# A change to a kernel

A Trainium2 kernel in Tile. Each change is traced through the code before it is run; then its result is given, and at the end why.

## The inputs

From the reference program:

~~~python
D_MODEL = 1024
BATCH = 1
SEQ = 1024
DEPTH = 1
MEM_LEN = 256
HD = 64
SB_HEADS = 8
FOX_HEADS = 8
MEM_HEADS = 4
MEM_HD = 128
D_SB = SB_HEADS * HD
D_FOX = FOX_HEADS * HD
D_MEM = MEM_HEADS * MEM_HD
N_BRANCH = 3
D_FF = 4 * D_MODEL
BLOCK_Q = 128
EPS = 1e-6
NEG_INF = -1e30
SPLITS = (D_SB, D_SB, D_SB, D_FOX, D_FOX, D_FOX, FOX_HEADS, D_MEM, N_BRANCH * D_MODEL)
D_IN = sum(SPLITS)
kernel_name = "hybrid_stickbreak_fox_memory_block"
_drawn_inputs = setup_inputs
def setup_inputs(seed: int = 0) -> dict:
    key = jax.random.key(seed)
    ks = jax.random.split(key, 20)
    def w(k, shape, fan_in):
        return jax.random.normal(k, shape, jnp.float32) * fan_in ** -0.5
    def gain(k, shape):
        return 1.0 + 0.02 * jax.random.normal(k, shape, jnp.float32)
    L = DEPTH
    return {
        "x": jax.random.normal(ks[0], (BATCH, SEQ, D_MODEL), jnp.float32),
        "mem": jax.random.normal(ks[1], (BATCH, MEM_LEN, D_MODEL), jnp.float32),
        "g_mix_norm": gain(ks[2], (L, D_MODEL)),
        "g_mem_norm": gain(ks[3], (L, D_MODEL)),
        "w_in": w(ks[4], (L, D_MODEL, D_IN), D_MODEL),
        "b_forget": 3.0 + 0.5 * jax.random.normal(ks[5], (L, FOX_HEADS), jnp.float32),
        "g_fox_q": gain(ks[6], (L, HD)),
        "g_fox_k": gain(ks[7], (L, HD)),
        "g_mem_q": gain(ks[8], (L, MEM_HD)),
        "g_mem_k": gain(ks[9], (L, MEM_HD)),
        "w_mem_kv": w(ks[10], (L, D_MODEL, 2 * D_MEM), D_MODEL),
        "w_branch_sb": w(ks[11], (L, D_SB, D_MODEL), D_SB),
        "w_branch_fox": w(ks[12], (L, D_FOX, D_MODEL), D_FOX),
        "w_branch_mem": w(ks[13], (L, D_MEM, D_MODEL), D_MEM),
        "w_out": w(ks[14], (L, D_MODEL, D_MODEL), D_MODEL),
        "g_mlp_norm": gain(ks[15], (L, D_MODEL)),
        "w_ff_up": w(ks[16], (L, D_MODEL, D_FF), D_MODEL),
        "w_ff_down": w(ks[17], (L, D_FF, D_MODEL), D_FF),
    }
def setup_inputs(seed=0):
    import zlib
    import numpy as np
    out = dict(_drawn_inputs(seed))
    spreads = {}
    factors = {'g_mix_norm': 5.439,
     'g_mem_norm': 8.0,
     'g_fox_q': 8.0,
     'g_fox_k': 8.0,
     'g_mem_q': 8.0,
     'g_mem_k': 8.0,
     'g_mlp_norm': 9.261}
    for name, (base, spread) in spreads.items():
        noise = np.random.default_rng([zlib.crc32(name.encode()), seed]).standard_normal(out[name].shape)
        drawn = base * np.exp(spread * noise) if base else spread * noise
        out[name] = __import__('jax').numpy.asarray(drawn.astype(out[name].dtype))
    for name, factor in factors.items():
        out[name] = (out[name] * factor).astype(out[name].dtype)
    return out
~~~

## The kernel

This version passes the check below. Parts that the changes do not touch are left out, as marked.

~~~python
from contextlib import ExitStack
import numpy as np
import concourse.bacc as _bacc
import concourse.bass as bass
import concourse.tile as tile
from concourse import mybir
from concourse.bass_utils import run_bass_kernel_spmd as _run
from concourse.masks import make_identity
from concourse._compat import with_exitstack
F32 = mybir.dt.float32
F32R = mybir.dt.float32r
I32 = mybir.dt.int32
AF = mybir.ActivationFunctionType
ALU = mybir.AluOpType
AX = mybir.AxisListType
P = 128
S = 1024
D = 1024
KD = D // P
ST = S // P
MEM = 256
HD = 64
DFF = 4096
EPS = 1e-6
NEG = -1e30
WS = 4 * 264
C_SBQ, C_SBK, C_SBV = 0, 512, 1024
C_FXQ, C_FXK, C_FXV = 1536, 2048, 2560
C_F, C_MQ, C_G = 3072, 3080, 3592
def f32(ap):
    return ap.bitcast(F32)
# ... lines 32 to 52 left out
):
    nc = tc.nc
    uid = [0]
    def nm(s):
        uid[0] += 1
        return f"{s}{uid[0]}"
    class Pool:
        def __init__(self, name, side=None, **tags):
            self.tags = tags
            self.cm = tc.tile_pool(name=name, bufs=1, reuse_waits="tile",
                                   **({"side": side} if side else {}))
            self.p = self.cm.__enter__()
        def t(self, tag, shape, dt=F32):
            return self.p.tile(shape, dt, tag=tag, name=nm(tag), bufs=self.tags[tag])
        def close(self):
            self.cm.__exit__(None, None, None)
    C = Pool("c", st=24, st16=8, ss=4)
    dram = ctx.enter_context(tc.tile_pool(name="dram", bufs=1, space=bass.MemoryType.DRAM))
    psum = ctx.enter_context(tc.tile_pool(name="ps", bufs=1, space=bass.MemoryType.PSUM))
    PSB = {"pp": 2, "sc": 3, "tr": 2, "pv": 1}
    def bank(tag):
        return psum.tile([P, 512], F32, tag=tag, name=nm(tag), bufs=PSB[tag])
    flip = [0]
    ROT = ("pp", "sc", "sc", "pp", "sc")
    def mmbank():
        flip[0] += 1
        return bank(ROT[flip[0] % 5])
    ident = C.p.tile([P, P], F32, tag="ident", name="ident")
    make_identity(nc, ident)
    tri = C.p.tile([P, P], F32, tag="tri", name="tri")
    nc.gpsimd.memset(tri, 0.0)
    nc.gpsimd.affine_select(out=tri, in_=tri, pattern=[[-1, P]], compare_op=ALU.is_ge,
                            fill=NEG, base=0, channel_multiplier=1)
    sm = C.p.tile([P, 8], F32, tag="sm", name="sm")
    zero, one = sm[:, 0:1], sm[:, 1:2]
    nc.vector.memset(zero, 0.0)
    nc.vector.memset(one, 1.0)
    gq2, gk2, gmq, gmk, bfg = (sm[:, i:i + 1] for i in range(2, 7))
    for h in range(2):
        nc.sync.dma_start(gq2[h * HD:(h + 1) * HD], g_fq)
        nc.sync.dma_start(gk2[h * HD:(h + 1) * HD], g_fk)
    nc.sync.dma_start(gmq, g_mq)
    nc.sync.dma_start(gmk, g_mk)
    nc.sync.dma_start(bfg[:8], b_forget)
    nc.vector.tensor_scalar(gq2, gq2, HD ** -0.5, None, ALU.mult)
    nc.vector.tensor_scalar(gmq, gmq, P ** -0.5, None, ALU.mult)
    o_scr = [dram.tile([512, S], F32, name=f"o_scr{b}", tag=f"o_scr{b}") for b in range(3)]
    gate_scr = dram.tile([3 * D, S], F32, name="gate_scr", tag="gate_scr")
    fq_scr = dram.tile([8, 4, S], F32, name="fq_scr", tag="fq_scr")
    fk_scr = dram.tile([8, 4, S], F32, name="fk_scr", tag="fk_scr")
    def stat(n, dt=F32):
        return (C.t("st", [P, 2], dt) if n <= 2 else C.t("st16", [P, 16], dt))[:, :n]
    def rsqrt(ss, n, inv):
        v = stat(n)
        nc.vector.tensor_scalar(v, ss, inv, EPS, ALU.mult, ALU.add)
        y0 = stat(n, I32)
        nc.vector.tensor_scalar(y0, v.bitcast(I32), -0.5, 1597463007.0, ALU.mult, ALU.add)
        y = y0.bitcast(F32)
        for _ in range(3):
            a = stat(n)
            nc.vector.scalar_tensor_tensor(a, y, -0.5, y, ALU.mult, ALU.mult)
            nc.vector.tensor_tensor(a, a, v, ALU.mult)
            y2 = stat(n)
            nc.vector.scalar_tensor_tensor(y2, a, 1.5, y, ALU.add, ALU.mult)
            y = y2
        return y
    def load_w(pieces, kk, n, pool=None):
        pool = pool or W
        raw = W.t("raw", [P, WS])[:, :kk * n].rearrange("p (k n) -> p k n", n=n)
        for off, src in pieces:
            m = src.shape[1]
            nc.sync.dma_start(raw[:, :, off:off + m], src.rearrange("(k p) n -> p k n", p=P))
        hi = pool.t("whi", [P, WS], F32R)[:, :kk * n].rearrange("p (k n) -> p k n", n=n)
        lo = pool.t("wlo", [P, WS], F32R)[:, :kk * n].rearrange("p (k n) -> p k n", n=n)
        nc.scalar.activation(hi, raw, AF.Copy)
        nc.vector.tensor_tensor(lo, raw, f32(hi), ALU.subtract)
        return hi, lo
    def mm3(ps, pairs):
        n = len(pairs)
        for i, ((lh, ll), (rh, rl)) in enumerate(pairs):
            nc.tensor.matmul(ps, lh, rh, start=(i == 0), stop=False)
            nc.tensor.matmul(ps, lh, rl, start=False, stop=False)
            nc.tensor.matmul(ps, ll, rh, start=False, stop=(i == n - 1))
    def normed_T(xt, gb, hi, lo, c0, scratch):
        ss = stat(1)
        xs = scratch()
        nc.scalar.activation(xs, xt, AF.Square, accum_out=ss)
        r = rsqrt(ss, 1, 1.0 / D)
        nc.vector.scalar_tensor_tensor(xs, xt, r, gb, ALU.mult, ALU.mult)
        for k4 in range(2):
            tr = bank("tr")
            for j in range(4):
                k = 4 * k4 + j
                nc.tensor.transpose(tr[:, j * P:(j + 1) * P], xs[:, k * P:(k + 1) * P], ident)
            tr4 = tr.rearrange("p (k s) -> p k s", s=P)
            h_ = hi[:, 4 * k4:4 * k4 + 4, c0:c0 + P]
            nc.scalar.activation(h_, tr4, AF.Copy)
            nc.vector.tensor_tensor(lo[:, 4 * k4:4 * k4 + 4, c0:c0 + P], tr4, f32(h_), ALU.subtract)
    def g_broadcast(pool, tag, g):
        gb = pool.t(tag, [P, D])
        nc.sync.dma_start(gb, g.partition_broadcast(P))
        return gb
    H = Pool("h", side="right", hi=1, lo=1)
    W = Pool("w", raw=2, whi=3, wlo=3)
    A = Pool("a", v=2, pth=3, ptl=2, e=3, r=2, o=3)
    N = Pool("n0", gb=2, xt=3, xs=3)
    hTh = H.t("hi", [P, KD, S], F32R)
    hTl = H.t("lo", [P, KD, S], F32R)
    vt = A.t("v", [P, 4096], F32R)
    mhh = vt[:, :2048].rearrange("p (k s) -> p k s", k=KD)
    mhl = vt[:, 2048:].rearrange("p (k s) -> p k s", k=KD)
    gb = g_broadcast(N, "gb", g_memn)
    for m in range(2):
        mt = N.t("xt", [P, D])
        nc.sync.dma_start(mt, mem[m * P:(m + 1) * P, :])
        normed_T(mt, gb, mhh, mhl, m * P, lambda: N.t("xs", [P, D]))
    gb = g_broadcast(N, "gb", g_mix)
    for s in range(ST):
        xt = N.t("xt", [P, D])
        nc.sync.dma_start(xt, x[s * P:(s + 1) * P, :])
        normed_T(xt, gb, hTh, hTl, s * P, lambda: N.t("xs", [P, D]))
    N.close()
    B = Pool("b", q=4, q2=4, k1=6, k2=6)
    vt = A.t("v", [P, 4096], F32R)
    mkh = vt[:, 0:1024].rearrange("p (h m) -> p h m", h=4)
    mkl = vt[:, 1024:2048].rearrange("p (h m) -> p h m", h=4)
    mvh = vt[:, 2048:3072].rearrange("p (j e) -> p j e", j=2)
    mvl = vt[:, 3072:4096].rearrange("p (j e) -> p j e", j=2)
    def head_stats(ps, ss, hd):
        sq = A.t("o", [P, 512])[:, :256]
        nc.scalar.activation(sq, ps, AF.Square)
        nc.vector.tensor_reduce(ss, sq.rearrange("p (h d) -> p h d", d=hd), AX.X, ALU.add)
    def natural(w2, hh, hl, s, n=256):
        ps = bank("pp")[:, :n]
        mm3(ps, [((hh[:, k, s * P:(s + 1) * P], hl[:, k, s * P:(s + 1) * P]),
                  (w2[k // 4][0][:, k % 4, :], w2[k // 4][1][:, k % 4, :])) for k in range(KD)])
        return ps
    def halves(w, cols):
        res = []
        for h in range(2):
            rows = slice(h * 512, (h + 1) * 512)
            pieces, off = [], 0
            for c0, n in cols:
                pieces.append((off, w[rows, c0:c0 + n]))
                off += n
            res.append(load_w(pieces, 4, off))
        return res
    for c in range(2):
        w2 = halves(w_kv, [(c * 256, 256)])
        raw = A.t("e", [P, D])[:, :512].rearrange("p (m d) -> p m d", m=2)
        ss = stat(4)
        for m in range(2):
            ps = natural(w2, mhh, mhl, m)
            nc.vector.tensor_copy(raw[:, m, :], ps)
            head_stats(ps, ss[:, 2 * m:2 * m + 2], P)
        r = rsqrt(ss, 4, 1.0 / P)
        raw4 = raw.rearrange("p m (h d) -> p (m h) d", h=2)
        nc.vector.tensor_tensor(raw4, raw4, r.unsqueeze(2).to_broadcast([P, 4, P]), ALU.mult)
        tr = bank("tr")
        for h in range(2):
            for m in range(2):
                nc.tensor.transpose(tr[:, (2 * h + m) * P:(2 * h + m + 1) * P],
                                    raw[:, m, h * P:(h + 1) * P], ident)
        dh = vt[:, 512 * c:512 * c + 512]
        dl = vt[:, 1024 + 512 * c:1024 + 512 * c + 512]
        nc.scalar.activation(dh, tr, AF.Copy, scale=gmk)
        nc.vector.scalar_tensor_tensor(dl, tr, gmk, f32(dh), ALU.mult, ALU.subtract)
    for c in range(2):
        w2 = halves(w_kv, [(512 + c * 256, 256)])
        for m in range(2):
            ps = natural(w2, mhh, mhl, m)
            dh = mvh[:, m, c * 256:(c + 1) * 256]
            nc.scalar.activation(dh, ps, AF.Copy)
            nc.vector.tensor_tensor(mvl[:, m, c * 256:(c + 1) * 256], ps, f32(dh), ALU.subtract)
    def mem_attention(h, half, qh, ql):
        pt_ = A.t("e", [P, D])
        pr = pt_.rearrange("p (t m) -> p t m", m=MEM)
        l = stat(4)
        for t2 in range(2):
            sc = bank("sc")
            for j in range(2):
                t = 2 * t2 + j
                mm3(sc[:, j * MEM:(j + 1) * MEM],
                    [((qh[:, t * P:(t + 1) * P], ql[:, t * P:(t + 1) * P]), (mkh[:, h, :], mkl[:, h, :]))])
            mx = stat(2)
            nc.vector.tensor_reduce(mx, sc.rearrange("p (t m) -> p t m", m=MEM), AX.X, ALU.max)
            nc.vector.tensor_scalar(mx, mx, -1.0, None, ALU.mult)
            for j in range(2):
                t = 2 * t2 + j
                nc.scalar.activation(pr[:, t, :], sc[:, j * MEM:(j + 1) * MEM], AF.Exp,
                                     bias=mx[:, j:j + 1], accum_out=l[:, t:t + 1])
        rl = stat(4)
        nc.vector.reciprocal(rl, l)
        for t in range(4):
            nc.vector.tensor_scalar(pr[:, t, :], pr[:, t, :], rl[:, t:t + 1], None, ALU.mult)
        pv = bank("pv")
        pairs = []
        for j in range(2):
            tr = bank("tr")
            for t in range(4):
                nc.tensor.transpose(tr[:, t * P:(t + 1) * P], pr[:, t, j * P:(j + 1) * P], ident)
            ph = A.t("pth", [P, 512], F32R)
            pl = A.t("ptl", [P, 512], F32R)
            nc.scalar.activation(ph, tr, AF.Copy)
            nc.vector.tensor_tensor(pl, tr, f32(ph), ALU.subtract)
            pairs.append(((mvh[:, j, h * P:(h + 1) * P], mvl[:, j, h * P:(h + 1) * P]), (ph, pl)))
        mm3(pv, pairs)
        ot = A.t("o", [P, 512])
        nc.scalar.activation(ot, pv, AF.Copy)
        nc.sync.dma_start(o_scr[2][h * P:(h + 1) * P, half * 512:(half + 1) * 512], ot)
    def mem_queries():
        for c in range(2):
            w2 = halves(w_in, [(C_MQ + c * 256, 256)])
            for half in range(2):
                raw = A.t("r", [P, D]).rearrange("p (t d) -> p t d", t=4)
                ss = stat(8)
                for t in range(4):
                    ps = natural(w2, hTh, hTl, 4 * half + t)
                    nc.vector.tensor_copy(raw[:, t, :], ps)
                    head_stats(ps, ss[:, 2 * t:2 * t + 2], P)
                r = rsqrt(ss, 8, 1.0 / P)
                raw8 = raw.rearrange("p t (h d) -> p (t h) d", h=2)
                nc.vector.tensor_tensor(raw8, raw8, r.unsqueeze(2).to_broadcast([P, 8, P]), ALU.mult)
                qs = []
                for h in range(2):
                    tr = bank("tr")
                    for t in range(4):
                        nc.tensor.transpose(tr[:, t * P:(t + 1) * P], raw[:, t, h * P:(h + 1) * P], ident)
                    qh = B.t("q", [P, 512], F32R)
                    ql = B.t("q2", [P, 512], F32R)
                    nc.scalar.activation(qh, tr, AF.Copy, scale=gmq)
                    nc.vector.scalar_tensor_tensor(ql, tr, gmq, f32(qh), ALU.mult, ALU.subtract)
                    qs.append((2 * c + h, half, qh, ql))
                yield qs
    def transposed(w, hh, hl, half):
        ps = bank("pp")
        mm3(ps, [((w[0][:, k, :], w[1][:, k, :]),
                  (hh[:, k, half * 512:half * 512 + 512], hl[:, k, half * 512:half * 512 + 512]))
                 for k in range(KD)])
        return ps
    def values(c0, extra=None):
        vt = A.t("v", [P, 4096], F32R).rearrange("p (s h d) -> p s h d", s=ST, h=4)
        w2 = halves(w_in, [(c0, 256 + (8 if extra is not None else 0))])
        for s in range(ST):
            ps = natural(w2, hTh, hTl, s, 264 if extra is not None else 256)
            p4 = ps[:, :256].rearrange("p (h d) -> p h d", h=4)
            nc.scalar.activation(vt[:, s, :, 0:HD], p4, AF.Copy)
            nc.vector.tensor_tensor(vt[:, s, :, HD:P], p4, f32(vt[:, s, :, 0:HD]), ALU.subtract)
            if extra is not None:
                nc.vector.tensor_copy(extra[:, s * 8:(s + 1) * 8], ps[:, 256:264])
            yield vt
    def causal_pv(h4, vt, g, es, ob, oc):
        pv = bank("pv")[:, :256]
        js = list(range(2 * g + 1, -1, -1))
        for b in range(g + 1):
            tr = bank("tr")
            ph = A.t("pth", [P, 512], F32R)
            pl = A.t("ptl", [P, 512], F32R)
            lo_c = 0
            for jj in range(2):
                j = js[2 * b + jj]
                for a in range(2):
                    if j > 2 * g + a:
                        nc.gpsimd.memset(f32(ph[:, 0:P]), 0.0)
                        nc.gpsimd.memset(f32(pl[:, 0:P]), 0.0)
                        lo_c = P
                        continue
                    nc.tensor.transpose(tr[:, jj * 256 + a * P:jj * 256 + (a + 1) * P],
                                        es[a][:, j * P:(j + 1) * P], ident)
            nc.scalar.activation(ph[:, lo_c:], tr[:, lo_c:], AF.Copy)
            nc.vector.tensor_tensor(pl[:, lo_c:], tr[:, lo_c:], f32(ph[:, lo_c:]), ALU.subtract)
            for jj in range(2):
                j = js[2 * b + jj]
                for i, p in enumerate((ph, pl)):
                    nc.tensor.matmul(pv, vt[:, j, h4, :], p[:, jj * 256:(jj + 1) * 256],
                                     start=(b == 0 and jj == 0 and i == 0),
                                     stop=(b == g and jj == 1 and i == 1))
        o = ob[:HD, oc:oc + 256]
        nc.scalar.activation(o, pv[HD:P, :], AF.Copy)
        nc.vector.tensor_tensor(o, o, pv[0:HD, :], ALU.add)
    def chunks(i):
        res, n = [], P * (i + 1)
        for c in range(0, n, 512):
            m = min(512, n - c)
            res.append((c, max(m, 256), m))
        return res
# ... lines 339 to 348 left out
                nc.tensor.matmul(sc, q, h["k1"][ci][:, :m], start=True, stop=False)
                nc.tensor.matmul(sc, q, h["k2"][ci][:, :m], start=False, stop=True)
# ... lines 351 to 361 left out
    def fox_scores(h, g):
        es = []
        for a in range(2):
# ... lines 365 to 367 left out
            q = h["q"][i // 4][:, (i % 4) * P:(i % 4 + 1) * P]
            q2 = h["q2"][i // 4][:68, (i % 4) * P:(i % 4 + 1) * P]
            ch = chunks(i)
            mx, l, scs = stat(2), stat(2), []
            for ci, (c, m, u) in enumerate(ch):
                sc = bank("sc")[:, :m]
                nc.tensor.matmul(sc, q, h["k1"][ci][:, :m], start=True, stop=False)
                nc.tensor.matmul(sc, q2, h["k2"][ci][:68, :m], start=False, stop=True)
                if c + u == n:
                    dg = sc[:, u - P:u]
                    nc.vector.tensor_tensor(dg, dg, tri, ALU.add)
                nc.vector.tensor_reduce(mx[:, ci:ci + 1], sc[:, :u], AX.X, ALU.max)
                scs.append(sc)
            nx = stat(1)
            if len(ch) == 2:
                nc.vector.tensor_tensor(nx, mx[:, 0:1], mx[:, 1:2], ALU.max)
                nc.vector.tensor_scalar(nx, nx, -1.0, None, ALU.mult)
            else:
                nc.vector.tensor_scalar(nx, mx[:, 0:1], -1.0, None, ALU.mult)
            for ci, (c, m, u) in enumerate(ch):
                nc.scalar.activation(e[:, c:c + u], scs[ci][:, :u], AF.Exp, bias=nx,
                                     accum_out=l[:, ci:ci + 1])
# ... lines 390 to 398 left out
    def new_heads(keys):
        return [{k: [None, None] for k in keys} for _ in range(2)]
    def sb_proj(p, heads):
        w = load_w([(0, w_in[:, C_SBQ + p * P:C_SBQ + (p + 1) * P])], 8, P)
        for half in range(2):
            ps = transposed(w, hTh, hTl, half)
            for b in range(2):
                q = heads[b]["q"][half] = B.t("q", [P, 512], F32R)
                src = ps[b * HD:(b + 1) * HD, :]
                nc.scalar.activation(q[:HD], src, AF.Copy)
                nc.vector.tensor_tensor(q[HD:], src, f32(q[:HD]), ALU.subtract)
        yield
        w = load_w([(0, w_in[:, C_SBK + p * P:C_SBK + (p + 1) * P])], 8, P)
        for half in range(2):
            ps = transposed(w, hTh, hTl, half)
            for b in range(2):
                k1 = heads[b]["k1"][half] = B.t("k1", [P, 512], F32R)
                k2 = heads[b]["k2"][half] = B.t("k2", [P, 512], F32R)
                src = ps[b * HD:(b + 1) * HD, :]
                nc.scalar.activation(k1[:HD], src, AF.Copy)
                nc.scalar.activation(k1[HD:], src, AF.Copy)
                nc.vector.tensor_tensor(k2[:HD], src, f32(k1[:HD]), ALU.subtract)
                nc.vector.tensor_tensor(k2[HD:], src, f32(k1[:HD]), ALU.subtract)
        yield
    def fox_proj(p, heads):
        w2 = halves(w_in, [(C_FXQ + p * P, P), (C_FXK + p * P, P)])
        for half in range(2):
            raw = A.t("r", [P, D]).rearrange("p (t d) -> p t d", t=4)
            ss = C.t("ss", [P, 16])
            for t in range(4):
                ps = natural(w2, hTh, hTl, 4 * half + t)
                nc.scalar.activation(raw[:, t, :], ps, AF.Copy)
                head_stats(ps, ss[:, 4 * t:4 * t + 4], HD)
                if t < 3:
                    yield
            r = rsqrt(ss, 16, 1.0 / HD)
            raw16 = raw.rearrange("p t (h d) -> p (t h) d", h=4)
            nc.vector.tensor_tensor(raw16, raw16, r.unsqueeze(2).to_broadcast([P, 16, HD]), ALU.mult)
            trs = []
            for qk in range(2):
                tr = bank("tr")
                for t in range(4):
                    nc.tensor.transpose(tr[:, t * P:(t + 1) * P], raw[:, t, qk * P:(qk + 1) * P], ident)
                g_ = (gq2, gk2)[qk]
                for b in range(2):
                    hs = slice(b * HD, (b + 1) * HD)
                    cols = slice(half * 512, half * 512 + 512)
                    src = tr[hs, :]
                    if qk == 0:
                        q = heads[b]["q"][half] = B.t("q", [P, 512], F32R)
                        q2 = heads[b]["q2"][half] = B.t("q2", [P, 512], F32R)
                        nc.sync.dma_start(f32(q2[HD:HD + 4, :]), fq_scr[2 * p + b, :, cols])
                        nc.scalar.activation(q[:HD], src, AF.Copy, scale=g_[hs])
                        nc.scalar.activation(q2[:HD], src, AF.Copy, scale=g_[hs])
                        nc.vector.scalar_tensor_tensor(q[HD:], src, g_[hs], f32(q[:HD]),
                                                       ALU.mult, ALU.subtract)
                    else:
                        k1 = heads[b]["k1"][half] = B.t("k1", [P, 512], F32R)
                        k2 = heads[b]["k2"][half] = B.t("k2", [P, 512], F32R)
                        nc.sync.dma_start(f32(k2[HD:HD + 4, :]), fk_scr[2 * p + b, :, cols])
                        nc.scalar.activation(k1[:HD], src, AF.Copy, scale=g_[hs])
                        nc.scalar.activation(k1[HD:], src, AF.Copy, scale=g_[hs])
                        nc.vector.scalar_tensor_tensor(k2[:HD], src, g_[hs], f32(k1[:HD]),
                                                       ALU.mult, ALU.subtract)
            yield
    def gates(b, func):
        for n in range(b * KD, (b + 1) * KD):
            w = load_w([(0, w_in[:, C_G + n * P:C_G + (n + 1) * P])], 8, P)
            for half in range(2):
                ps = transposed(w, hTh, hTl, half)
                gt = A.t("o", [P, 512])
                nc.scalar.activation(gt, ps, func)
                nc.sync.dma_start(gate_scr[n * P:(n + 1) * P, half * 512:(half + 1) * 512], gt)
            yield
    def forget_rows(fn):
        y = A.t("r", [P, D])[:8]
        for half in range(2):
            ps = bank("pp")
            for t in range(4):
                s = 4 * half + t
                nc.tensor.transpose(ps[:8, t * P:(t + 1) * P], fn[:, s * 8:(s + 1) * 8], ident)
            nc.vector.tensor_scalar(y[:, half * 512:half * 512 + 512], ps[:8, :], bfg[:8], None, ALU.add)
        e = A.t("r", [P, D])[:8]
        nc.vector.scalar_tensor_tensor(e, y, -1.0, y, ALU.mult, ALU.min)
        nc.scalar.activation(e, e, AF.Exp)
        nc.scalar.activation(e, e, AF.Ln, bias=one[:8])
        nc.vector.scalar_tensor_tensor(y, y, 0.0, e, ALU.min, ALU.subtract)
        nc.vector.tensor_tensor_scan(out=y, data0=y, data1=zero[:8].to_broadcast([8, S]), initial=0.0,
                                     op0=ALU.add, op1=ALU.add)
        for half in range(2):
            cols = slice(half * 512, half * 512 + 512)
            yh = y[:, cols]
            for sgn, dst, r0, o0 in ((1.0, fq_scr, 0, 2), (-1.0, fk_scr, 2, 0)):
                fh = A.t("pth", [P, 512], F32R)[:8]
                fl = A.t("ptl", [P, 512], F32R)[:8]
                nc.scalar.activation(fh, yh, AF.Copy, scale=sgn)
                nc.vector.scalar_tensor_tensor(fl, yh, sgn, f32(fh), ALU.mult, ALU.subtract)
                nc.sync.dma_start(dst[:, r0, cols], f32(fh))
                nc.sync.dma_start(dst[:, r0 + 1, cols], f32(fl))
                on = A.t("pth", [P, 512], F32R)[:8]
                nc.gpsimd.memset(f32(on), 1.0)
                nc.sync.dma_start(dst[:, o0, cols], f32(on))
                nc.sync.dma_start(dst[:, o0 + 1, cols], f32(on))
    class Fill:
        def __init__(self):
            self.q = []
        def add(self, gen, n):
            self.q.append([gen, n])
        def left(self):
            return sum(n for _, n in self.q)
        def step(self, n):
            while n > 0 and self.q:
                try:
                    next(self.q[0][0])
                    self.q[0][1] -= 1
                    n -= 1
                except StopIteration:
                    self.q.pop(0)
        def drain(self):
            while self.q:
                self.step(1)
    def attend(scores, heads, vt, hbase, scr, fills):
        seq = [(b, g) for b in range(2) for g in range(4)]
        es = scores(heads[0], 0)
        ob = None
        for n, (b, g) in enumerate(seq):
            nxt = scores(heads[seq[n + 1][0]], seq[n + 1][1]) if n + 1 < len(seq) else None
            fills(n)
            if g % 2 == 0:
                ob = A.t("o", [P, 512])
            causal_pv((hbase + b) % 4, vt, g, es, ob, (g % 2) * 256)
            if g % 2 == 1:
                r0 = (hbase + b) * HD
                nc.sync.dma_start(scr[r0:r0 + HD, (g // 2) * 512:(g // 2) * 512 + 512], ob[:HD, :])
            es = nxt
    def run(gen):
        last = None
        for last in gen:
            pass
        return last
    holder = {}
    def values_to(key, c0, extra=None):
        for vt in values(c0, extra):
            holder[key] = vt
            yield
    fox_order = (2, 3, 0, 1)
    fn = C.p.tile([P, 64], F32, tag="fn", name="fn")
    heads = new_heads(("q", "k1", "k2"))
    prev = []
    for qs in mem_queries():
# ... lines 549 to 552 left out
    for q_ in prev:
        mem_attention(*q_)
    run(values_to("sb0", C_SBV))
    gate_fill = Fill()
    gate_fill.add(gates(2, AF.Sigmoid), 8)
    gate_fill.add(gates(0, AF.Sigmoid), 8)
    for p in range(4):
        nh = new_heads(("q", "q2", "k1", "k2"))
        late = Fill()
        if p < 3:
            late.add(sb_proj(p + 1, nh), 2)
        else:
            late.add(fox_proj(fox_order[0], nh), 8)
        def fills(n, p=p, late=late):
            if n % 2 == 0:
                gate_fill.step(1)
            if p == 1 and n == 5:
                run(values_to("sb1", C_SBV + 256))
            if p == 3 and n == 1:
                run(values_to("fx1", C_FXV + 256, fn))
                forget_rows(fn)
            if n >= 4:
                late.step((n % 2) if p < 3 else 2)
        attend(sb_scores, heads, holder["sb0" if p < 2 else "sb1"], 2 * p, o_scr[0], fills)
        late.drain()
        heads = nh
    gate_fill.drain()
    order = ((2, 2), (0, 0), (1, 1))
    def branch(bi, gpool, gtag, ttag):
        b, sc_ = order[bi]
        os_ = [None] * 4
        ks = (2, 3, 0, 1)
        for k in ks:
            raw = W.t("raw", [P, WS])[:, :S]
            nc.sync.dma_start(raw, o_scr[sc_][k * P:(k + 1) * P, :])
            oh, ol = O.t("oh", [P, S], F32R), O.t("ol", [P, S], F32R)
            nc.scalar.activation(oh, raw, AF.Copy)
            nc.vector.tensor_tensor(ol, raw, f32(oh), ALU.subtract)
            os_[k] = (oh, ol)
        for d2 in range(4):
            w = load_w([(0, w_br[b][:, d2 * 256:(d2 + 1) * 256])], 4, 256)
            for dd in range(2):
                d = 2 * d2 + dd
                gt = gpool.t(gtag, [P, S])
                nc.sync.dma_start(gt, gate_scr[b * D + d * P:b * D + (d + 1) * P, :])
                if b == 1:
                    nc.scalar.activation(gt, gt, AF.Sigmoid)
                for half in range(2):
                    cols = slice(half * 512, half * 512 + 512)
                    ps = bank("pp") if bi < 2 else mmbank()
                    mm3(ps, [((w[0][:, k, dd * P:(dd + 1) * P], w[1][:, k, dd * P:(dd + 1) * P]),
                              (os_[k][0][:, cols], os_[k][1][:, cols])) for k in ks])
                    a_ = acc[d][:, cols]
                    if bi == 0:
                        nc.vector.tensor_tensor(a_, ps, gt[:, cols], ALU.mult)
                        continue
                    tm = gpool.t(ttag, [P, 512])
                    nc.vector.tensor_tensor(tm, ps, gt[:, cols], ALU.mult)
                    nc.vector.tensor_tensor(a_, a_, tm, ALU.add)
                    if bi == 2:
                        nc.scalar.activation(mh[:, d, cols], a_, AF.Copy)
                        nc.vector.tensor_tensor(ml[:, d, cols], a_, f32(mh[:, d, cols]), ALU.subtract)
            yield
    gate_fill.add(gates(1, AF.Copy), 8)
    for n_, p in enumerate(fox_order):
        nh = new_heads(("q", "q2", "k1", "k2"))
        late = Fill()
        if n_ < 3:
            late.add(fox_proj(fox_order[n_ + 1], nh), 8)
        else:
            gate_fill.drain()
            H.close()
            X = Pool("x", side="right", x=8)
            O = Pool("o", side="right", oh=4, ol=4)
            acc = [X.t("x", [P, S]) for _ in range(KD)]
            late.add(branch(0, A, "r", "o"), 4)
            late.add(branch(1, A, "r", "o"), 4)
        def fills(n, n_=n_, late=late):
            if n_ == 0 and n == 1:
                run(values_to("fx0", C_FXV))
            if n_ < 3:
                if n in (0, 2, 3):
                    gate_fill.step(1)
                if n >= 4:
                    late.step(2)
            else:
                late.step(1)
        attend(fox_scores, heads, holder["fx0" if p < 2 else "fx1"], 2 * p, o_scr[1], fills)
        late.drain()
        heads = nh
    B.close()
    A.close()
    M = Pool("m", h=1, l=1)
    G = Pool("g", gt=3, tmp=2)
    mh = M.t("h", [P, KD, S], F32R)
    ml = M.t("l", [P, KD, S], F32R)
    run(branch(2, G, "gt", "tmp"))
    G.close()
    O.close()
    H2 = Pool("h2", side="right", hi=1, lo=1)
    N = Pool("n", gb=1, xs=1)
    h2h, h2l = H2.t("hi", [P, KD, S], F32R), H2.t("lo", [P, KD, S], F32R)
    gb = g_broadcast(N, "gb", g_mlp)
    xm = []
    for s in range(ST):
        t = X.t("x", [P, D])
        nc.sync.dma_start(t, x[s * P:(s + 1) * P, :])
        xm.append(t)
    for c in range(4):
        w2 = halves(w_out, [(c * 256, 256)])
        for s in range(ST):
            ps = mmbank()[:, :256]
            ts_ = slice(s * P, (s + 1) * P)
            mm3(ps, [((mh[:, k, ts_], ml[:, k, ts_]),
                      (w2[k // 4][0][:, k % 4, :], w2[k // 4][1][:, k % 4, :])) for k in range(KD)])
            a_ = xm[s][:, c * 256:(c + 1) * 256]
            nc.vector.tensor_tensor(a_, a_, ps, ALU.add)
            if c == 3:
                normed_T(xm[s], gb, h2h, h2l, s * P, lambda: N.t("xs", [P, D]))
    N.close()
    M.close()
    U = Pool("u", uh=6, ul=6, t=4, whi=2, wlo=2)
    NF = DFF // P
    us = [None] * NF
    def up(f):
        w = load_w([(0, w_up[:, f * P:(f + 1) * P])], 8, P)
        uh, ul = U.t("uh", [P, S], F32R), U.t("ul", [P, S], F32R)
        for half in range(2):
            cols = slice(half * 512, half * 512 + 512)
            ps = mmbank()
            mm3(ps, [((w[0][:, k, :], w[1][:, k, :]), (h2h[:, k, cols], h2l[:, k, cols]))
# ... lines 684 to 691 left out
        cs = slice(ch * 512, ch * 512 + 512)
        w2 = [load_w([(0, w_down[(4 * fc + 2 * j) * P:(4 * fc + 2 * j + 2) * P, cs])], 2, 512, U)
              for j in range(2)]
# ... lines 695 to 703 left out
    NC_ = NF // 4
# ... lines 705 to 722 left out
def kernel(x, mem, g_mix_norm, g_mem_norm, w_in, b_forget, g_fox_q, g_fox_k, g_mem_q, g_mem_k,
# ... lines 724 to 733 left out
    aps = {k: nc.dram_tensor(k, v.shape, F32, kind="ExternalInput").ap() for k, v in arrays.items()}
    out = nc.dram_tensor("out_0_dram", (S, D), F32, kind="ExternalOutput").ap()
# ... lines 736 to 744 left out
~~~

## The check

Each version is built for the chip and then run in the instruction-level simulator with its race detector on. The run must end, and the outputs must be finite and agree with the reference within bounds. A version can fail by a data race, a semaphore race, a deadlock, NaN or inf, wrong values, a read of memory that it has not written, or a refusal by the build. The simulator fills memory that was never written with NaN and refuses most reads of bytes that still belong to an earlier tile. Tile gives a tile its slot at its first write; tiles of one tag take their slots in the order in which the code first writes them, while other ready work may be reordered; a deadlock over slots is found when the kernel is built. The race detector takes semaphore waits and drains, with what follows from them, as order. Queue order serves between TensorE's matmuls and transposes, except in the row-tile case below; on another engine it does not order a compute instruction's write after an earlier compute instruction's read, whatever the distance. It also counts as data races, when nothing orders them, two engines on one PSUM bank and 32-partition quadrant, reads included; two matmuls from different row tiles of one tiling mode into one bank and quadrant; and two Pool instructions in which different Q7 cores both read or both write the same 16 partitions, the cores being counted from each operand's start partition. A wait on an engine's compute instruction covers its earlier compute instructions. Most reads of SBUF or PSUM bytes last written under another tensor's name are refused, padding included.

## Change 1, to the kernel above

~~~diff
--- before.py
+++ after.py
@@ -69,11 +69,11 @@
     C = Pool("c", st=24, st16=8, ss=4)
     dram = ctx.enter_context(tc.tile_pool(name="dram", bufs=1, space=bass.MemoryType.DRAM))
     psum = ctx.enter_context(tc.tile_pool(name="ps", bufs=1, space=bass.MemoryType.PSUM))
-    PSB = {"pp": 2, "sc": 3, "tr": 2, "pv": 1}
+    PSB = {"pp": 3, "sc": 2, "tr": 2, "pv": 1}
     def bank(tag):
         return psum.tile([P, 512], F32, tag=tag, name=nm(tag), bufs=PSB[tag])
     flip = [0]
-    ROT = ("pp", "sc", "sc", "pp", "sc")
+    ROT = ("pp", "sc", "pp", "sc", "pp")
     def mmbank():
         flip[0] += 1
         return bank(ROT[flip[0] % 5])
@@ -88,14 +88,6 @@
     nc.vector.memset(zero, 0.0)
     nc.vector.memset(one, 1.0)
     gq2, gk2, gmq, gmk, bfg = (sm[:, i:i + 1] for i in range(2, 7))
-    for h in range(2):
-        nc.sync.dma_start(gq2[h * HD:(h + 1) * HD], g_fq)
-        nc.sync.dma_start(gk2[h * HD:(h + 1) * HD], g_fk)
-    nc.sync.dma_start(gmq, g_mq)
-    nc.sync.dma_start(gmk, g_mk)
-    nc.sync.dma_start(bfg[:8], b_forget)
-    nc.vector.tensor_scalar(gq2, gq2, HD ** -0.5, None, ALU.mult)
-    nc.vector.tensor_scalar(gmq, gmq, P ** -0.5, None, ALU.mult)
     o_scr = [dram.tile([512, S], F32, name=f"o_scr{b}", tag=f"o_scr{b}") for b in range(3)]
     gate_scr = dram.tile([3 * D, S], F32, name="gate_scr", tag="gate_scr")
     fq_scr = dram.tile([8, 4, S], F32, name="fq_scr", tag="fq_scr")
@@ -133,58 +125,86 @@
             nc.tensor.matmul(ps, lh, rh, start=(i == 0), stop=False)
             nc.tensor.matmul(ps, lh, rl, start=False, stop=False)
             nc.tensor.matmul(ps, ll, rh, start=False, stop=(i == n - 1))
-    def normed_T(xt, gb, hi, lo, c0, scratch):
+    def sum_squares(xt, junk):
         ss = stat(1)
-        xs = scratch()
-        nc.scalar.activation(xs, xt, AF.Square, accum_out=ss)
+        nc.scalar.activation(junk, xt, AF.Square, accum_out=ss)
+        return ss
+    def normed_T(xt, g2, hi, lo, c0, pool, ss, by_pool=False):
+        if by_pool:
+            xg = pool.t("xg", [P, D])
+            for k4 in range(2):
+                cs = slice(k4 * 512, k4 * 512 + 512)
+                nc.gpsimd.tensor_tensor(xg[:, cs], xt[:, cs], g2[k4], ALU.mult)
         r = rsqrt(ss, 1, 1.0 / D)
-        nc.vector.scalar_tensor_tensor(xs, xt, r, gb, ALU.mult, ALU.mult)
+        xh = []
+        for k4 in range(2):
+            cs = slice(k4 * 512, k4 * 512 + 512)
+            xs = pool.t("xs", [P, 512])
+            if by_pool:
+                nc.vector.tensor_scalar(xs, xg[:, cs], r, None, ALU.mult)
+            else:
+                nc.vector.scalar_tensor_tensor(xs, xt[:, cs], r, g2[k4], ALU.mult, ALU.mult)
+            xh.append(xs)
         for k4 in range(2):
             tr = bank("tr")
             for j in range(4):
-                k = 4 * k4 + j
-                nc.tensor.transpose(tr[:, j * P:(j + 1) * P], xs[:, k * P:(k + 1) * P], ident)
+                nc.tensor.transpose(tr[:, j * P:(j + 1) * P], xh[k4][:, j * P:(j + 1) * P], ident)
             tr4 = tr.rearrange("p (k s) -> p k s", s=P)
             h_ = hi[:, 4 * k4:4 * k4 + 4, c0:c0 + P]
             nc.scalar.activation(h_, tr4, AF.Copy)
             nc.vector.tensor_tensor(lo[:, 4 * k4:4 * k4 + 4, c0:c0 + P], tr4, f32(h_), ALU.subtract)
-    def g_broadcast(pool, tag, g):
-        gb = pool.t(tag, [P, D])
-        nc.sync.dma_start(gb, g.partition_broadcast(P))
-        return gb
+    def g_broadcast(pool, g):
+        row = pool.t("row", [1, D + P])
+        nc.vector.memset(row[:, D:], 1.0)
+        nc.sync.dma_start(row[:, :D], g)
+        res = []
+        for half in range(2):
+            b = bank("sc")
+            nc.tensor.matmul(b, row[:, D:], row[:, half * 512:half * 512 + 512], start=True, stop=True)
+            res.append(b)
+        return res
     H = Pool("h", side="right", hi=1, lo=1)
     W = Pool("w", raw=2, whi=3, wlo=3)
-    A = Pool("a", v=2, pth=3, ptl=2, e=3, r=2, o=3)
-    N = Pool("n0", gb=2, xt=3, xs=3)
+    A = Pool("a", v=2, pth=2, ptl=2, e=3, r=2, o=3, ob=1)
+    N = Pool("n0", gb=1, xt=3, xj=1, xs=2, xg=1, row=1)
     hTh = H.t("hi", [P, KD, S], F32R)
     hTl = H.t("lo", [P, KD, S], F32R)
     vt = A.t("v", [P, 4096], F32R)
     mhh = vt[:, :2048].rearrange("p (k s) -> p k s", k=KD)
     mhl = vt[:, 2048:].rearrange("p (k s) -> p k s", k=KD)
-    gb = g_broadcast(N, "gb", g_memn)
+    mts = []
     for m in range(2):
         mt = N.t("xt", [P, D])
         nc.sync.dma_start(mt, mem[m * P:(m + 1) * P, :])
-        normed_T(mt, gb, mhh, mhl, m * P, lambda: N.t("xs", [P, D]))
-    gb = g_broadcast(N, "gb", g_mix)
-    for s in range(ST):
-        xt = N.t("xt", [P, D])
-        nc.sync.dma_start(xt, x[s * P:(s + 1) * P, :])
-        normed_T(xt, gb, hTh, hTl, s * P, lambda: N.t("xs", [P, D]))
-    N.close()
-    B = Pool("b", q=4, q2=4, k1=6, k2=6)
+        mts.append(mt)
+    gbm = g_broadcast(N, g_memn)
+    for m in range(2):
+        normed_T(mts[m], gbm, mhh, mhl, m * P, N, sum_squares(mts[m], N.t("xg", [P, D])))
+    gbx = N.t("gb", [P, D])
+    for half, b in enumerate(g_broadcast(N, g_mix)):
+        nc.scalar.activation(gbx[:, half * 512:half * 512 + 512], b, AF.Copy)
+    gbx = [gbx[:, :512], gbx[:, 512:]]
+    def norm_x(s0, s1):
+        for s in range(s0, s1):
+            xt = N.t("xt", [P, D])
+            nc.sync.dma_start(xt, x[s * P:(s + 1) * P, :])
+            ss = sum_squares(xt, N.t("xj", [P, D]))
+            normed_T(xt, gbx, hTh, hTl, s * P, N, ss, True)
     vt = A.t("v", [P, 4096], F32R)
     mkh = vt[:, 0:1024].rearrange("p (h m) -> p h m", h=4)
     mkl = vt[:, 1024:2048].rearrange("p (h m) -> p h m", h=4)
     mvh = vt[:, 2048:3072].rearrange("p (j e) -> p j e", j=2)
     mvl = vt[:, 3072:4096].rearrange("p (j e) -> p j e", j=2)
     def head_stats(ps, ss, hd):
-        sq = A.t("o", [P, 512])[:, :256]
+        sq = A.t("o", [P, 512])
         nc.scalar.activation(sq, ps, AF.Square)
         nc.vector.tensor_reduce(ss, sq.rearrange("p (h d) -> p h d", d=hd), AX.X, ALU.add)
-    def natural(w2, hh, hl, s, n=256):
-        ps = bank("pp")[:, :n]
-        mm3(ps, [((hh[:, k, s * P:(s + 1) * P], hl[:, k, s * P:(s + 1) * P]),
+    def natural(w2, hh, hl, s, n=256, cnt=2):
+        ps = bank("pp")[:, :cnt * n]
+        for i in range(cnt):
+            ts_ = slice((s + i) * P, (s + i + 1) * P)
+            mm3(ps[:, i * n:(i + 1) * n],
+                [((hh[:, k, ts_], hl[:, k, ts_]),
                   (w2[k // 4][0][:, k % 4, :], w2[k // 4][1][:, k % 4, :])) for k in range(KD)])
         return ps
     def halves(w, cols):
@@ -199,12 +219,12 @@
         return res
     for c in range(2):
         w2 = halves(w_kv, [(c * 256, 256)])
+        norm_x(2 * c, 2 * c + 2)
         raw = A.t("e", [P, D])[:, :512].rearrange("p (m d) -> p m d", m=2)
         ss = stat(4)
-        for m in range(2):
-            ps = natural(w2, mhh, mhl, m)
-            nc.vector.tensor_copy(raw[:, m, :], ps)
-            head_stats(ps, ss[:, 2 * m:2 * m + 2], P)
+        ps = natural(w2, mhh, mhl, 0)
+        nc.vector.tensor_copy(raw, ps.rearrange("p (m d) -> p m d", m=2))
+        head_stats(ps, ss, P)
         r = rsqrt(ss, 4, 1.0 / P)
         raw4 = raw.rearrange("p m (h d) -> p (m h) d", h=2)
         nc.vector.tensor_tensor(raw4, raw4, r.unsqueeze(2).to_broadcast([P, 4, P]), ALU.mult)
@@ -219,11 +239,21 @@
         nc.vector.scalar_tensor_tensor(dl, tr, gmk, f32(dh), ALU.mult, ALU.subtract)
     for c in range(2):
         w2 = halves(w_kv, [(512 + c * 256, 256)])
-        for m in range(2):
-            ps = natural(w2, mhh, mhl, m)
-            dh = mvh[:, m, c * 256:(c + 1) * 256]
-            nc.scalar.activation(dh, ps, AF.Copy)
-            nc.vector.tensor_tensor(mvl[:, m, c * 256:(c + 1) * 256], ps, f32(dh), ALU.subtract)
+        norm_x(4 + 2 * c, 6 + 2 * c)
+        ps = natural(w2, mhh, mhl, 0).rearrange("p (m d) -> p m d", m=2)
+        dh = mvh[:, :, c * 256:(c + 1) * 256]
+        nc.scalar.activation(dh, ps, AF.Copy)
+        nc.vector.tensor_tensor(mvl[:, :, c * 256:(c + 1) * 256], ps, f32(dh), ALU.subtract)
+    for h in range(2):
+        nc.sync.dma_start(gq2[h * HD:(h + 1) * HD], g_fq)
+        nc.sync.dma_start(gk2[h * HD:(h + 1) * HD], g_fk)
+    nc.sync.dma_start(gmq, g_mq)
+    nc.sync.dma_start(gmk, g_mk)
+    nc.sync.dma_start(bfg[:8], b_forget)
+    nc.vector.tensor_scalar(gq2, gq2, HD ** -0.5, None, ALU.mult)
+    nc.vector.tensor_scalar(gmq, gmq, P ** -0.5, None, ALU.mult)
+    N.close()
+    B = Pool("b", q=4, q2=4, k1=6, k2=6)
     def mem_attention(h, half, qh, ql):
         pt_ = A.t("e", [P, D])
         pr = pt_.rearrange("p (t m) -> p t m", m=MEM)
@@ -266,10 +296,10 @@
             for half in range(2):
                 raw = A.t("r", [P, D]).rearrange("p (t d) -> p t d", t=4)
                 ss = stat(8)
-                for t in range(4):
+                for t in range(0, 4, 2):
                     ps = natural(w2, hTh, hTl, 4 * half + t)
-                    nc.vector.tensor_copy(raw[:, t, :], ps)
-                    head_stats(ps, ss[:, 2 * t:2 * t + 2], P)
+                    nc.vector.tensor_copy(raw[:, t:t + 2, :], ps.rearrange("p (t d) -> p t d", t=2))
+                    head_stats(ps, ss[:, 2 * t:2 * t + 4], P)
                 r = rsqrt(ss, 8, 1.0 / P)
                 raw8 = raw.rearrange("p t (h d) -> p (t h) d", h=2)
                 nc.vector.tensor_tensor(raw8, raw8, r.unsqueeze(2).to_broadcast([P, 8, P]), ALU.mult)
@@ -293,11 +323,13 @@
     def values(c0, extra=None):
         vt = A.t("v", [P, 4096], F32R).rearrange("p (s h d) -> p s h d", s=ST, h=4)
         w2 = halves(w_in, [(c0, 256 + (8 if extra is not None else 0))])
-        for s in range(ST):
-            ps = natural(w2, hTh, hTl, s, 264 if extra is not None else 256)
-            p4 = ps[:, :256].rearrange("p (h d) -> p h d", h=4)
-            nc.scalar.activation(vt[:, s, :, 0:HD], p4, AF.Copy)
-            nc.vector.tensor_tensor(vt[:, s, :, HD:P], p4, f32(vt[:, s, :, 0:HD]), ALU.subtract)
+        cnt = 1 if extra is not None else 2
+        for s in range(0, ST, cnt):
+            ps = natural(w2, hTh, hTl, s, 264 if extra is not None else 256, cnt)
+            p4 = ps[:, :256 * cnt].rearrange("p (s h d) -> p s h d", s=cnt, h=4)
+            vs = vt[:, s:s + cnt]
+            nc.scalar.activation(vs[:, :, :, 0:HD], p4, AF.Copy)
+            nc.vector.tensor_tensor(vs[:, :, :, HD:P], p4, f32(vs[:, :, :, 0:HD]), ALU.subtract)
             if extra is not None:
                 nc.vector.tensor_copy(extra[:, s * 8:(s + 1) * 8], ps[:, 256:264])
             yield vt
@@ -372,7 +404,7 @@
             for ci, (c, m, u) in enumerate(ch):
                 sc = bank("sc")[:, :m]
                 nc.tensor.matmul(sc, q, h["k1"][ci][:, :m], start=True, stop=False)
-                nc.tensor.matmul(sc, q2, h["k2"][ci][:68, :m], start=False, stop=True)
+                holder["mm"] = nc.tensor.matmul(sc, q2, h["k2"][ci][:68, :m], start=False, stop=True)
                 if c + u == n:
                     dg = sc[:, u - P:u]
                     nc.vector.tensor_tensor(dg, dg, tri, ALU.add)
@@ -425,11 +457,11 @@
         for half in range(2):
             raw = A.t("r", [P, D]).rearrange("p (t d) -> p t d", t=4)
             ss = C.t("ss", [P, 16])
-            for t in range(4):
+            for t in range(0, 4, 2):
                 ps = natural(w2, hTh, hTl, 4 * half + t)
-                nc.scalar.activation(raw[:, t, :], ps, AF.Copy)
-                head_stats(ps, ss[:, 4 * t:4 * t + 4], HD)
-                if t < 3:
+                nc.scalar.activation(raw[:, t:t + 2, :], ps.rearrange("p (t d) -> p t d", t=2), AF.Copy)
+                head_stats(ps, ss[:, 4 * t:4 * t + 8], HD)
+                if t < 2:
                     yield
             r = rsqrt(ss, 16, 1.0 / HD)
             raw16 = raw.rearrange("p t (h d) -> p (t h) d", h=4)
@@ -499,6 +531,7 @@
                 nc.gpsimd.memset(f32(on), 1.0)
                 nc.sync.dma_start(dst[:, o0, cols], f32(on))
                 nc.sync.dma_start(dst[:, o0 + 1, cols], f32(on))
+    holder = {}
     class Fill:
         def __init__(self):
             self.q = []
@@ -525,7 +558,7 @@
             nxt = scores(heads[seq[n + 1][0]], seq[n + 1][1]) if n + 1 < len(seq) else None
             fills(n)
             if g % 2 == 0:
-                ob = A.t("o", [P, 512])
+                ob = A.t("ob", [P, 512])
             causal_pv((hbase + b) % 4, vt, g, es, ob, (g % 2) * 256)
             if g % 2 == 1:
                 r0 = (hbase + b) * HD
@@ -536,7 +569,6 @@
         for last in gen:
             pass
         return last
-    holder = {}
     def values_to(key, c0, extra=None):
         for vt in values(c0, extra):
             holder[key] = vt
@@ -562,7 +594,7 @@
         if p < 3:
             late.add(sb_proj(p + 1, nh), 2)
         else:
-            late.add(fox_proj(fox_order[0], nh), 8)
+            late.add(fox_proj(fox_order[0], nh), 4)
         def fills(n, p=p, late=late):
             if n % 2 == 0:
                 gate_fill.step(1)
@@ -572,25 +604,27 @@
                 run(values_to("fx1", C_FXV + 256, fn))
                 forget_rows(fn)
             if n >= 4:
-                late.step((n % 2) if p < 3 else 2)
+                late.step((n % 2) if p < 3 else 1)
         attend(sb_scores, heads, holder["sb0" if p < 2 else "sb1"], 2 * p, o_scr[0], fills)
         late.drain()
         heads = nh
     gate_fill.drain()
     order = ((2, 2), (0, 0), (1, 1))
-    def branch(bi, gpool, gtag, ttag):
-        b, sc_ = order[bi]
-        os_ = [None] * 4
-        ks = (2, 3, 0, 1)
-        for k in ks:
-            raw = W.t("raw", [P, WS])[:, :S]
-            nc.sync.dma_start(raw, o_scr[sc_][k * P:(k + 1) * P, :])
-            oh, ol = O.t("oh", [P, S], F32R), O.t("ol", [P, S], F32R)
-            nc.scalar.activation(oh, raw, AF.Copy)
-            nc.vector.tensor_tensor(ol, raw, f32(oh), ALU.subtract)
-            os_[k] = (oh, ol)
+    ks = (2, 3, 0, 1)
+    def load_o(bi, k, pool):
+        raw = W.t("raw", [P, WS])[:, :S]
+        nc.sync.dma_start(raw, o_scr[order[bi][1]][k * P:(k + 1) * P, :])
+        oh, ol = pool.t("oh", [P, S], F32R), pool.t("ol", [P, S], F32R)
+        nc.scalar.activation(oh, raw, AF.Copy)
+        nc.vector.tensor_tensor(ol, raw, f32(oh), ALU.subtract)
+        return oh, ol
+    def branch_w(bi, d2):
+        return load_w([(0, w_br[order[bi][0]][:, d2 * 256:(d2 + 1) * 256])], 4, 256)
+    def branch(bi, gpool, gtag, ttag, os_=None, ws=()):
+        b = order[bi][0]
+        os_ = os_ or {k: load_o(bi, k, O) for k in ks}
         for d2 in range(4):
-            w = load_w([(0, w_br[b][:, d2 * 256:(d2 + 1) * 256])], 4, 256)
+            w = ws[d2] if d2 < len(ws) else branch_w(bi, d2)
             for dd in range(2):
                 d = 2 * d2 + dd
                 gt = gpool.t(gtag, [P, S])
@@ -618,7 +652,7 @@
         nh = new_heads(("q", "q2", "k1", "k2"))
         late = Fill()
         if n_ < 3:
-            late.add(fox_proj(fox_order[n_ + 1], nh), 8)
+            late.add(fox_proj(fox_order[n_ + 1], nh), 4)
         else:
             gate_fill.drain()
             H.close()
@@ -634,25 +668,37 @@
                 if n in (0, 2, 3):
                     gate_fill.step(1)
                 if n >= 4:
+                    late.step(1)
+            elif n < 6:
+                late.step(1)
+            elif n == 6:
+                with tc.issue_after(holder["mm"].ins):
                     late.step(2)
-            else:
-                late.step(1)
+                B.close()
+                holder["O2"] = Pool("o2", side="right", oh=4, ol=4)
+                holder["of"] = {k: load_o(2, k, holder["O2"]) for k in ks[:3]}
         attend(fox_scores, heads, holder["fx0" if p < 2 else "fx1"], 2 * p, o_scr[1], fills)
         late.drain()
         heads = nh
-    B.close()
+    O2, of = holder["O2"], holder["of"]
+    ws = [branch_w(2, d2) for d2 in range(2)]
+    of[ks[3]] = load_o(2, ks[3], O2)
     A.close()
     M = Pool("m", h=1, l=1)
-    G = Pool("g", gt=3, tmp=2)
+    G = Pool("g", gt=2, tmp=1)
     mh = M.t("h", [P, KD, S], F32R)
     ml = M.t("l", [P, KD, S], F32R)
-    run(branch(2, G, "gt", "tmp"))
+    run(branch(2, G, "gt", "tmp", of, ws))
     G.close()
+    O2.close()
     O.close()
     H2 = Pool("h2", side="right", hi=1, lo=1)
-    N = Pool("n", gb=1, xs=1)
+    N = Pool("n", gb=1, xs=2)
+    sq8 = N.p.tile([P, 32], F32, tag="sq8", name="sq8")
     h2h, h2l = H2.t("hi", [P, KD, S], F32R), H2.t("lo", [P, KD, S], F32R)
-    gb = g_broadcast(N, "gb", g_mlp)
+    gb = N.t("gb", [P, D])
+    nc.sync.dma_start(gb, g_mlp.partition_broadcast(P))
+    gb = [gb[:, :512], gb[:, 512:]]
     xm = []
     for s in range(ST):
         t = X.t("x", [P, D])
@@ -667,8 +713,11 @@
                       (w2[k // 4][0][:, k % 4, :], w2[k // 4][1][:, k % 4, :])) for k in range(KD)])
             a_ = xm[s][:, c * 256:(c + 1) * 256]
             nc.vector.tensor_tensor(a_, a_, ps, ALU.add)
+            nc.scalar.activation(ps, a_, AF.Square, accum_out=sq8[:, 4 * s + c:4 * s + c + 1])
             if c == 3:
-                normed_T(xm[s], gb, h2h, h2l, s * P, lambda: N.t("xs", [P, D]))
+                ss = stat(1)
+                nc.vector.tensor_reduce(ss, sq8[:, 4 * s:4 * s + 4], AX.X, ALU.add)
+                normed_T(xm[s], gb, h2h, h2l, s * P, N, ss)
     N.close()
     M.close()
     U = Pool("u", uh=6, ul=6, t=4, whi=2, wlo=2)
~~~

### Trace

1. The diff in order.
   - `PSB` becomes pp 3, sc 2, tr 2, pv 1, and `ROT` is remixed.
   - The small loads into `sm` (gq2, gk2, gmq, gmk, bfg) and the two scalings leave the top.
   - `normed_T` is split: `sum_squares`, half-width `xs`, and a Pool product `xg`.
   - `g_broadcast` becomes K=1 matmuls into two "sc" banks.
   - Pools A and N change tags: pth 2, new ob, xj, xg, row.
   - `norm_x` is interleaved with the memory projections.
   - `natural` takes `cnt`, filling a whole bank; `head_stats` is 512 wide.
   - The `sm` loads reappear after the two `w_kv` loops, before `N.close()`; B opens there.
   - `mem_queries`, `values` and `fox_proj` go in pairs; the yield count of `fox_proj` drops from 8 to 4.
   - `holder` moves up and keeps a matmul; `ob` gets its own tag.
   - `load_o`, `branch_w`, pool O2, early `B.close()`, and `issue_after` are new.
   - The tail uses `sq8` and writes a Square into PSUM.

2. PSUM. 3+2+2+1 = 8 banks, all of the memory. `fox_scores` holds one "sc" bank per chunk until its Exp; `chunks(7)` gives n = 1024, so c = 0 and 512: two banks, which two slots cover. `sb_scores` is partly left out, so its live count is not established. `mmbank` holds one bank at a time.

3. Moved `sm` loads. What had they fed, and when? `gq2, gk2, gmq, gmk, bfg = (sm[:, i:i + 1] for i in range(2, 7))` makes gmk column 5 of `sm`. At the top only `nc.vector.memset(zero, 0.0)` and `nc.vector.memset(one, 1.0)` remain, covering columns 0 and 1. Column 5 is written only by `nc.sync.dma_start(gmk, g_mk)`, which now follows both `for c in range(2)` loops over `w_kv`.
   Trip c = 0 of the first loop contains `nc.scalar.activation(dh, tr, AF.Copy, scale=gmk)` and `nc.vector.scalar_tensor_tensor(dl, tr, gmk, f32(dh), ALU.mult, ALU.subtract)`; c = 1 repeats them. All four reads precede the write in the code. Could the DMA be scheduled first? Dependencies follow program order: the later DMA is a write after those reads and must wait for them. So the reads meet bytes that nothing has written. No other line writes `sm[:, 5:6]`, and `sm` sits in C, allocated once near the start, so no earlier tile plausibly supplied the bytes.
   The other columns: gmq is read in `mem_queries` and gq2, gk2 in `fox_proj`, bfg in `forget_rows`; all are called after the new load place. Only gmk is read early.

4. What follows from step 3. Never-written bytes are NaN, so `dh` (in `mkh`) and `dl` (in `mkl`) would be NaN, then the scores in `mem_attention`, and onward to the output. The cause is the unwritten read; the NaN is its consequence.

5. `g_broadcast`. `row` is [1, 1152]; the memset fills 1024..1151 with ones and the DMA 0..1023. The stationary operand is [1, 128], the moving one [1, 512], the output one bank. The second call needs the single `row` slot after the first two matmuls, and both "sc" slots after the memory rows' products; neither waits on anything later. The exact shape of the gain argument is in left-out lines.
   In the memory case `scalar_tensor_tensor` has one tensor input in PSUM and one in SBUF; the Trainium skill's PSUM page allows one tensor input from PSUM. The Pool product in `norm_x` reads `gbx`, copied to SBUF, so Pool never touches PSUM.

6. Paired groups in one bank. `natural` with cnt 2 and n 256 runs 24 matmuls into columns 0..255, then 24 into 256..511. Does the second `start=True` harm the first half? It clears bits over the bank, not data, per the same PSUM page, and the first group has already issued its last accumulate. The data survive.
   Shapes: fox pairs give `sq` 8 groups of 64 into `ss[:, 4*t:4*t+8]`, t = 0 and 2, filling 16. Memory queries give 4 groups of 128 into `ss[:, 2*t:2*t+4]`, filling 8. `values` uses s = 0, 2, 4, 6 with a [P, 2, 4, 64] view; with `extra` it stays at cnt 1, 264 columns.

7. Slots in A. `mem_attention` holds two "pth" and two "ptl" until `mm3`: exactly two slots. `forget_rows` takes fh, then on, with each released after its DMAs. "ob" has one slot: g = 0 and 1 fill it, the DMA reads it, g = 2 reuses it. No cycle appears.

8. Space. A stays 69632 bytes: one 2048-byte slot moved from pth to ob. With H 65536, W 33792 and B 40960 the sum is 209920, unchanged from the passing kernel, beside an unaltered C. The first N is 4096+12288+4096+4096+4096+4608 = 33280, smaller than B. The tight new point is W 33792 + M 65536 + G 10240 + X 32768 + O 32768 + O2 32768 = 207872. C adds 512+512+32+192+512+256+256 = 2272; with each of the 24 "st" slots rounded to 32 bytes, 2848. That gives 210720 against about 212,800, so it fits.

9. Early close of B at n = 6. `nxt = scores(...)` for seq[7] is emitted before `fills(6)`, so no score matmul on B's heads follows. `late` has 8 steps: six for n = 0..5, two at n = 6. `load_o(2, k, ...)` reads rows of k = 2, 3, 0 from `o_scr[1]`, finished by earlier pairs; k = 1, written by the current pair, is loaded after `attend` returns. O2 lies above O on the right and is closed before it. `issue_after` points at an earlier matmul, so its edge runs forward only.

10. Tail. `nc.scalar.activation(ps, a_, AF.Square, accum_out=...)` writes fp32 to PSUM after VectorE has read `ps`, a tracked dependency. `sq8` columns 4s..4s+3 are all written by c = 3, before the reduction. `N` has xs and gb, which that path needs.

11. Weighing. The forecast is failure by step 3, certain on any schedule: gmk is read in the first memory-key loop before its only write. It should show first as a read of never-written memory, with NaN spreading from it as the alternative label. Nothing else printed gives a fault.

Verdict before the run: it reads memory that it has not written, or goes out of bounds (chance of passing: 3 in 100).

### Result

The version read memory that it had not written, or went out of bounds.

~~~text
RuntimeError: Attempt to read data for sbuf tensor sm_73 (id: 8) accessed memory that's uninitialized
~~~

## Trying a fix

Step 3 of the trace already found this fault: `sm_73` in the message is the tile `sm`, and `gmk` is its column 5, read by `scale=gmk` ahead of `nc.sync.dma_start(gmk, g_mk)`. A repair has to load that column before the first `w_kv` loop; the other moved columns are read late enough.

~~~diff
--- before.py
+++ after.py
@@ -185,4 +185,5 @@
         nc.scalar.activation(gbx[:, half * 512:half * 512 + 512], b, AF.Copy)
     gbx = [gbx[:, :512], gbx[:, 512:]]
+    nc.sync.dma_start(gmk, g_mk)
     def norm_x(s0, s1):
         for s in range(s0, s1):
@@ -249,5 +250,4 @@
         nc.sync.dma_start(gk2[h * HD:(h + 1) * HD], g_fk)
     nc.sync.dma_start(gmq, g_mq)
-    nc.sync.dma_start(gmk, g_mk)
     nc.sync.dma_start(bfg[:8], b_forget)
     nc.vector.tensor_scalar(gq2, gq2, HD ** -0.5, None, ALU.mult)
~~~

The load of `gmk` now precedes both trips of the memory-key loop, so each read of column 5 waits for the DMA as a read after a write. The other small loads stay late, before `mem_queries`. No tile, slot or byte is added, so the space totals stand. The remaining risk is a second fault that the early stop hid, in the paired groups, the early `B.close()` or the tail; the trace found none there. Chance of passing: 87 in 100.

The patched version passed the check.

The run confirms that loading `gmk` before the first `w_kv` loop ends the refused read; the patched version was not run on a chip. The patch cures the fault: both reads in each trip now follow the write. It gives up only the late place of one small load; the rest of the change stays. The load need not stand before the loop, as the try put it: any place in the code ahead of the first read in trip c = 0 would serve, and so would its old place at the top.

## Why change 1 failed

The check fails reads such as this one of memory that the version has not written, and Tile takes its dependencies from the order of the code, so a load placed after a read waits for that read instead of supplying it. Before the change, the load at the top stood ahead of every read.

By the code a chip would be harmed too (not run): the memory keys would be scaled by whatever bytes column 5 held, not by the gain.

The trace in hindsight. The forecast was right. Step 3 decided it, and its claim about the column holds. Step 4 followed NaN into `mkh` and `mkl`; the simulator refused the read first, as step 11 had ranked it.

The space sums recount: 209920, 33280 and 210720 against about 212,800. The pass of the patched version, which keeps all the rest, settles for this check the doubts in steps 5 to 10: the PSUM broadcast, the paired groups, the slots, the early `B.close()` and the Square into `ps`. It also covers the live "sc" banks of `sb_scores`, which step 2 left open because of left-out lines.

To carry over. When a change moves a load or another write later in the code, list every part of the tile that it fills and find the first read of each; one part read before the new place, with no earlier write that supplies its value, is a fault, even if all the others are read after it.
